# A change to a kernel

A Trainium2 kernel in raw Bass. Each change is traced through the code before it is run; then its result is given, and at the end why.

## The inputs

From the reference program:

~~~python
D_MODEL = 1024
BATCH = 1
SEQ = 1024
DEPTH = 1
DEC_BATCH = 8
DEC_SEQ = 8
PAST_LEN = 1024
PAGE_SIZE = 128
MIX_WIDTH = D_MODEL
LRU_WIDTH = MIX_WIDTH // 2
LRU_BLOCKS = 8
LRU_BLOCK = LRU_WIDTH // LRU_BLOCKS
CONV_WIDTH = 4
LRU_C = 8.0
ATTN_HEADS = 8
HEAD_DIM = (MIX_WIDTH - LRU_WIDTH) // ATTN_HEADS
KV_HEADS = 2
GROUP = ATTN_HEADS // KV_HEADS
WINDOW = 128
ROPE_THETA = 10000.0
N_MEM = 256
X_HEADS = 4
X_HEAD_DIM = D_MODEL // X_HEADS
D_FF = 2816
EPS = 1e-6
Q_WIDTH = ATTN_HEADS * HEAD_DIM
KV_WIDTH = KV_HEADS * HEAD_DIM
IN_COLS = 2 * LRU_WIDTH + Q_WIDTH + 2 * KV_WIDTH
kernel_name = 'hymba_rglru_swa_macaron_memxattn_step'
~~~

The reference program's inputs, by name, type and shape:

~~~text
x_prompt: float32 [1, 1024, 1024]
x_sample: float32 [8, 8, 1024]
mem_prompt: float32 [1, 256, 1024]
cache_mem_k: float32 [1, 8, 256, 4, 256]
cache_mem_v: float32 [1, 8, 256, 4, 256]
cache_swa_k: float32 [1, 8, 128, 2, 64]
cache_swa_v: float32 [1, 8, 128, 2, 64]
state_conv: float32 [1, 8, 3, 512]
state_lru_h: float32 [1, 8, 512]
g_ffn1: float32 [1, 1024]
w1_gate: float32 [1, 1024, 2816]
w1_up: float32 [1, 1024, 2816]
w1_down: float32 [1, 2816, 1024]
g_mix: float32 [1, 1024]
w_in: float32 [1, 1024, 1792]
conv_w: float32 [1, 4, 512]
conv_b: float32 [1, 512]
w_a: float32 [1, 8, 64, 64]
b_a: float32 [1, 512]
w_i: float32 [1, 8, 64, 64]
b_i: float32 [1, 512]
lam: float32 [1, 512]
sink: float32 [1, 8]
g_lru_out: float32 [1, 512]
g_attn_out: float32 [1, 512]
w_out: float32 [1, 1024, 1024]
g_xattn: float32 [1, 1024]
g_mem: float32 [1, 1024]
w_cq: float32 [1, 1024, 1024]
w_ck: float32 [1, 1024, 1024]
w_cv: float32 [1, 1024, 1024]
w_co: float32 [1, 1024, 1024]
g_ffn2: float32 [1, 1024]
w2_gate: float32 [1, 1024, 2816]
w2_up: float32 [1, 1024, 2816]
w2_down: float32 [1, 2816, 1024]
g_final: float32 [1024]
~~~

## The kernel

This version passes the check below. Parts that the changes do not touch are left out, as marked.

~~~python
from contextlib import ExitStack
import numpy as np
import concourse.bass as bass
from concourse import mybir
F32 = mybir.dt.float32
F32R = mybir.dt.float32r
ALU = mybir.AluOpType
ACT = mybir.ActivationFunctionType
AX_X = mybir.AxisListType.X
P = 128
D = 1024
KT = D // P
SEQ = 1024
NS, LS = 8, 8
TS = NS * LS
T = TS + SEQ
FF = 2816
FT = FF // P
FI = FT // 2
LRU = 512
LT = LRU // P
HD = 64
NH = 8
WIN = 128
NB = SEQ // WIN
KVH = 2
GRP = NH // KVH
NM = 256
# ... lines 29 to 34 stand in the diff
NC = len(CH)
HALVES = [(0, T // 2), (T // 2, T // 2)]
M_U, M_G, M_Q, M_K, M_V = 0, 4, 8, 12, 13
DOWN_BANKS = (6, 7, 0, 3, 1, 4, 2, 5)
COLS = {}
# ... lines 40 to 43 left out
    COLS[_name] = (_n, _w)
    _n += _w
NCST = _n
SM_CP, SM_CS, SM_HP, SM_HS = 0, LT * 3, LT * 3 + LT * NS * 3, LT * 3 + LT * NS * 3 + LT
NSM = SM_HS + LT * NS
PAIR_IN, PAIR_KV, PAIR_OUT, PAIR_CQ, PAIR_CO, PAIRS = 0, 7, 15, 19, 23, 27
GROUPS = [(PAIR_IN, PAIR_KV, 0, NC), (PAIR_KV, PAIR_OUT, 7 * NC, 0), (PAIR_OUT, PAIRS, 7 * NC, NC)]
NORMS = ("ffn1", "mix", "lru", "mem", "attn", "xattn", "ffn2", "final")
_SQUARES = {"lru": 2 * LT, "mem": 1, "attn": 2 * LT}
SQ0 = {k: sum(_SQUARES.get(j, 2 * KT) for j in NORMS[:n]) for n, k in enumerate(NORMS)}
SUM0 = {k: sum(1 if j == "mem" else NC for j in NORMS[:n]) for n, k in enumerate(NORMS)}
# ... lines 55 to 58 left out
    def __init__(self, eng, sem, base=0):
        self.eng, self.sem, self.base, self.n = eng, sem, base, 0
# ... lines 61 to 66 left out
def build(nc, t_in, t_out):
    ctx = ExitStack()
    with ctx:
        def sem(name):
            return ctx.enter_context(nc.semaphore(name))
# ... lines 72 to 77 left out
        ROW = 4 * T
# ... lines 79 to 87 left out
        rstd = at("rstd", [P, T], RS0)
# ... lines 89 to 94 left out
        cst = at("cst", [P, NCST], C0)
# ... lines 96 to 99 left out
        acc = at("acc", [P, T], ACC0)
        sq = at("sq", [P, T], ACC0 + ROW)
# ... lines 102 to 111 left out
        mix = at("mix", [P, IN_T, T], P0)
# ... lines 113 to 118 left out
        mem_raw = at("mem_raw", [P, KT, NM], P0 + M_G * ROW + 8192)
        lru_rstd = at("lru_rstd", [P, T], P0 + IN_T * ROW)
# ... lines 121 to 141 left out
        memn_hi = here("memn_hi", [P, KT, NM], F32R)
        memn_lo = here("memn_lo", [P, KT, NM], F32R)
# ... lines 144 to 154 left out
        xq = at("xq", [P, KT, T], P0 + 33792)
# ... lines 156 to 165 left out
        y_s = here("y_s", [P, NM])
        ck_T = [here(f"ck_T{s}", [P, KT, NM]) for s in range(2)]
        cv_n = [here(f"cv_n{s}", [P, 2, D]) for s in range(2)]
        y = at("y", [P, KT, T], P0)
        ps = ctx.enter_context(nc.psum_tensor("ps", [P, 8, 512], F32))
# ... lines 171 to 184 stand in the diff
        ssq_mm, ssq_ev = sem("ssq_mm"), sem("ssq_ev")
        rms_done, rstd_done = sem("rms_done"), sem("rstd_done")
# ... lines 187 to 190 left out
        ffn = {"ffn1": ffn_sems("ffn1"), "ffn2": ffn_sems("ffn2")}
# ... lines 192 to 195 left out
        STAGES = ("in", "out", "cq", "co")
        g_ev = {k: sem(f"{k}_ev") for k in STAGES}
        conv_done = sem("conv_done")
        conv_back = sem("conv_back")
        gate_gelu = sem("gate_gelu")
# ... lines 201 to 207 stand in the diff
        lru_s = sem("lru_s")
        lru_y = sem("lru_y")
# ... lines 210 to 223 stand in the diff
        s_rot_mm, s_rope, s_sc_mm, s_nmax, s_exp, s_p = (
            sem("s_rot_mm"), sem("s_rope"), sem("s_sc_mm"), sem("s_nmax"), sem("s_exp"), sem("s_p"))
        s_pt_mm, s_pt_ev, s_pv_mm, s_o_ev = sem("s_pt_mm"), sem("s_pt_ev"), sem("s_pv_mm"), sem("s_o_ev")
# ... lines 227 to 237 stand in the diff
            return t_in["w_plain"][s, p, :, :, :]
        @block.sync
        def _(sp):
# ... lines 241 to 266 left out
            sp.dma_start(cst[:, :], t_in["cst"]).then_inc(cst_in, 16)
# ... lines 268 to 277 left out
            sp.wait_ge(g_ev["in"], 6 + 3)
            sp.dma_start(bd[:, :, :, :], t_in["bd"]).then_inc(bd_in, 16)
            load_pairs(3, PAIR_KV)
            sp.wait_ge(lru_y, LT)
            sp.dma_start(mem_raw[:, :, :], t_in["mem"]).then_inc(mem_in, 16)
            load_pairs(PAIR_KV, PAIR_KV + 1)
            sp.wait_ge(w_mm[1], groups_before(PAIR_KV))
            for dst, src in ((rotm, "rotm"), (rope_cos, "cos"), (rope_sin, "sin"), (ident, "ident")):
                sp.dma_start(dst[:, :], t_in[src]).then_inc(rope_tab, 16)
            sp.dma_start(masks[:, :, :], t_in["masks"]).then_inc(swa_tab, 16)
            sp.wait_ge(lru_normed, LT)
            sp.wait_ge(mem_normed, 1)
# ... lines 290 to 303 left out
            with sp.Fori(1, NS // 2) as i:
                for s in range(2):
                    sp.wait_ge(x_sc_mm, i * 2 + (s - 1))
                    load_keys(i * 2 + s, s)
                    sp.wait_ge(y_mm, i * 2 + (s - 1))
# ... lines 309 to 311 left out
            sp.wait_ge(act_lo_done, SPLIT0["co"] + NC * KT)
# ... lines 313 to 317 left out
        def _(pool):
# ... lines 319 to 364 left out
            pool.wait_ge(rstd_done, SUM0["lru"] + NC)
            for ct in range(LT):
                pool.tensor_tensor(mix[:, M_U + ct, :], mix[:, M_U + ct, :], lru_rstd[:, :], ALU.mult)\
                    .then_inc(lru_normed, 1)
            for s in range(2):
                pool.wait_ge(mem_mm, 1 + s)
                split_plain(s, PAIR_KV + 1)
            with pool.Fori(1, NB // 2) as i:
                for s in range(2):
                    pool.wait_ge(mem_mm, i * 4)
                    split_plain(s, i * 2 + PAIR_KV)
                for s in range(2):
                    pool.wait_ge(mem_mm, i * 4 + (1 + s))
                    split_plain(s, i * 2 + (PAIR_KV + 1))
            for s in range(2):
                pool.wait_ge(mem_mm, 2 * NB)
                split_plain(s, PAIR_OUT)
            split_pairs(PAIR_OUT + 1, PAIRS, PAIR_OUT, 7 * NC)
            f = ffn["ffn2"]
            pool.wait_ge(w_mm[0], groups_before(PAIRS))
            pool.wait_ge(stored, 16 * 9)
# ... lines 386 to 391 stand in the diff
                ins = None
                for n, (wh, wl, ah, al) in enumerate(pairs):
# ... lines 394 to 398 left out
            def product(out, wh, wl, c, feed):
                o, n = CH[c]
                for k in range(KT):
                    if feed:
                        pe.wait_ge(act_lo_done, SPLIT0[feed] + c * KT + k + 1)
# ... lines 404 to 406 left out
            def sum_squares(key, chunks, adds, src=acc):
                pe.wait_ge(sq_used, SQ0[key] + adds)
                for c, (o, n) in enumerate(chunks):
                    if c >= 2:
# ... lines 411 to 417 stand in the diff
                    pe.wait_ge(f["gu_split"], t + 1)
                for c, (o, n) in enumerate(CH):
                    if taken:
                        taken(c)
                    product(ps[:, c, 0:n], w_hi[s], w_lo[s], c, feed).then_inc(f["gate_mm"], 1)
# ... lines 423 to 430 stand in the diff
                    m, c = (n_ % KT, n_ // KT) if by_chunk else divmod(n_, NC)
                    bank = DOWN_BANKS[n_ % 8]
                    o, n = CH[c]
# ... lines 434 to 437 left out
                        pe.wait_ge(f["gate_ev" if bank < 3 else "up_ev"], t_before * NC + bank % 3 + 1)
# ... lines 439 to 445 stand in the diff
                        pe.wait_ge(f["up_ev"], t * NC + c + 1)
                    return taken
                def after_down(j):
                    def taken(c):
                        at_ = max(DOWN_BANKS.index(c), DOWN_BANKS.index(3 + c))
# ... lines 451 to 457 stand in the diff
                    down(f, i - 1, i * 2)
                    gu(f, i * 2 + 1, 1, taken=after_down(i - 1))
                down(f, FI - 1, FT - 1, by_chunk)
            def tile(stage, p, s, n0, feed=None):
                pe.wait_ge(w_split[s], p + 1)
                for c, (o, n) in enumerate(CH):
                    pe.wait_ge(g_ev[stage], n0 + c + 1)
                    ins = product(ps[:, 3 * s + c, 0:n], w_hi[s], w_lo[s], c, feed)
                    ins.then_inc(w_mm[s], 1)
            def plain(stage, pair0, pairs, feed, norm=None):
                tile(stage, pair0, 0, 0, feed=feed)
                if norm:
                    sum_squares(norm, CH, 2 * KT)
                tile(stage, pair0, 1, NC)
                with pe.Fori(1, pairs) as i:
# ... lines 473 to 479 stand in the diff
                    pe.wait_ge(bd_in, 16)
                    pe.wait_ge(ssq_ev, SUM0["mix"] + NC)
                for j in range(2 * NC):
                    n_ = ct * 2 * NC + j
                    o, n = CH[j % NC]
# ... lines 485 to 488 left out
            plain("in", PAIR_IN, 4, "mix", norm="mix")
            for m in range(8, IN_T):
                if m < 8 + LT:
                    lru_gates(m - 8)
                tile("in", m // 2, m % 2, m * NC)
                if m == IN_T - 2:
                    sum_squares("lru", CH, 2 * LT)
                    pe.wait_ge(ssq_ev, SUM0["lru"] + NC)
            sum_squares("mem", [(0, NM)], 1, sq)
            pe.wait_ge(ssq_ev, SUM0["mem"] + 1)
            pe.wait_ge(g_ev["in"], 6 + 3 * IN_T)
            pe.wait_ge(rope_tab, 64)
            def blk(b):
                return bass.ds(b * WIN + TS, WIN)
            def rotate(b):
                if not (isinstance(b, int) and b == 0):
                    pe.wait_ge(rot_ev, b)
                if not isinstance(b, int) or b > 1:
                    pe.wait_ge(o_ev, b - 1)
                    pe.wait_ge(vt_ev, b - 1)
                    pe.wait_ge(kv_ev, b * 2 - 3)
                pe.matmul(ps[:, 6, :], rotm[:, :], mix[:, M_Q:M_Q + GRP, blk(b)], start=True, stop=True)
                pe.matmul(ps[:, 7, 0:WIN], rotm[:, :], mix[:, M_K, blk(b)], start=True, stop=True)\
                  .then_inc(rot_mm, 1)
            def scores(b):
                pe.wait_ge(rope_done, b + 1)
                pe.wait_ge(sc_taken, b + 1)
# ... lines 516 to 521 left out
                ins.then_inc(sc_mm, 1)
            def turn_v(b):
                pe.wait_ge(v_st, b + 1)
                pe.wait_ge(kv_ev, b * 2 + 1)
                pe.transpose(ps[:, 7, WIN:2 * WIN], v_b[:, :], ident[:, :]).then_inc(vt_mm, 1)
# ... lines 527 to 539 left out
            def memory_tile(b, s, j):
                for slot in ((j,) if s == 0 else (0, 1)):
                    pe.wait_ge(w_split[slot], b + (PAIR_KV + 1))
                pe.wait_ge(kv_ev, b * 2 + j + 1)
# ... lines 544 to 552 left out
                ins.then_inc(mem_mm, 1)
            def block_step(b, s, more=True, rot=True):
                if more:
                    scores(b + 1)
                pe.wait_ge(p_done, b + 1)
# ... lines 558 to 561 left out
                pe.wait_ge(vt_ev, b + 1)
                if rot:
                    pe.wait_ge(rot_ev, b + 3)
# ... lines 565 to 584 left out
            def sample_scores():
                pe.wait_ge(kvc_in, 48)
                pe.wait_ge(s_rope, 1)
                pe.wait_ge(sc_taken, NB + 1)
                for b in range(NS):
                    for kv in range(KVH):
                        r = slice(kv * HD, kv * HD + HD)
                        q = qs_r[r, b, :, :]
                        out = ps[32 * (b % 4):32 * (b % 4) + 32, (b // 4) * 2 + kv, 0:WIN + LS]
                        pe.matmul(out[:, 0:WIN], q, kc_T[r, b, :], start=True, stop=True)
                        ins = pe.matmul(out[:, WIN:WIN + LS], q, ks_r[r, b * LS:(b + 1) * LS], start=True, stop=True)
                ins.then_inc(s_sc_mm, 1)
            rotate(0)
            scores(0)
            rotate(1)
            pe.wait_ge(rot_ev, 2)
            turn_v(0)
            pe.wait_ge(memn_lo_done, 1)
            with pe.Fori(0, NB // 2 - 1) as i:
# ... lines 604 to 622 left out
            ins.then_inc(s_pv_mm, 1)
            sum_squares("attn", CH, 2 * LT)
            plain("out", PAIR_OUT, 4, "cat")
# ... lines 626 to 638 stand in the diff
                        ins = pe.matmul(ps[32 * h:32 * h + 32, 2, 0:NM], qs_b[:, 2 * h + d, :],
                                        ck_T[s][:, 2 * h + d, :], start=(d == 0), stop=(d == 1))
                ins.then_inc(x_sc_mm, 1)
            def back():
# ... lines 643 to 649 stand in the diff
                    for mt in range(2):
# ... lines 651 to 656 stand in the diff
                for mt in range(2):
                    ins = pe.transpose(ps[:, 5, mt * P:(mt + 1) * P], ys_m[s][:, mt * P:(mt + 1) * P], x_id[:, :])
                ins.then_inc(x_pt_mm, 1)
            def x_weigh(b, half, s):
                pe.wait_ge(x_pt_ev, b + 2)
                pe.wait_ge(cv_in[s], half * 16 + 16)
# ... lines 663 to 666 left out
                ins.then_inc(y_mm, 1)
                pe.wait_ge(x_o_ev, b + 1)
# ... lines 669 to 671 left out
                                        mem_v[:, mt, kt * P:(kt + 1) * P], xp_T[:, mt, kt // 2, :],
                                        start=(mt == 0), stop=(mt == 1))
# ... lines 674 to 683 stand in the diff
                x_step(i * 2, i, 0)
                x_step(i * 2 + 1, i, 1)
            x_step(NB - 2, NB // 2 - 1, 0)
            x_step(NB - 1, NB // 2 - 1, 1, more=False)
# ... lines 688 to 694 stand in the diff
            def squares(key, tiles, src, ready):
                for m in range(tiles):
                    square(key, m, src(m), ready)
            def square(key, m, src, ready):
                ready(m)
                for h, (o, n) in enumerate(HALVES):
                    if not (isinstance(m, int) and m == 0):
                        act.wait_ge(sq_used, m * 2 + (SQ0[key] + h - 1))
                    act.activation(sq[:, o:o + n], src[:, o:o + n], ACT.Square).then_inc(sq_done, 1)
            def rms(key, chunks=CH, of=rstd):
# ... lines 705 to 715 stand in the diff
                for c, (o, n) in enumerate(CH):
                    act.wait_ge(f["gate_ev"], t * NC + c + 1)
# ... lines 718 to 720 left out
                for c, (o, n) in enumerate(CH):
                    act.wait_ge(f["hid_f"], t * NC + c + 1)
                    act.activation(hid_hi[s][:, o:o + n], hid_t[:, o:o + n], ACT.Copy).then_inc(f["hid_hi"], 1)
            def lru_parameters():
                act.wait_ge(lru_sp, 1)
                act.activation(lrup[:, 2, :], lrup[:, 2, :], ACT.Exp, scale=-1.0).then_inc(lru_sp, 1)
            def ffn_layer(f, between=lambda: None):
                ffn_tile(f, 0, 0, None)
                ffn_tile(f, 1, 1, None)
                between()
                with act.Fori(1, FI) as i:
                    ffn_tile(f, i * 2, 0, i * (NC * KT))
                    ffn_tile(f, i * 2 + 1, 1, i * (NC * KT))
            def x_tile(k):
                return x[:, k, :]
            act.wait_ge(cst_in, 16)
            hi_parts("ffn1", x_tile, "g_ffn1", ready=lambda c: act.wait_ge(x_in[c], 16))
            squares("ffn1", KT, x_tile, lambda m: None)
            rms("ffn1")
            ffn_layer(ffn["ffn1"], lru_parameters)
            hi_parts("mix", x_tile, "g_mix",
                     ready=lambda c: act.wait_ge(ffn["ffn1"]["dn_ev"], 8 + (FI - 1) * NC * KT + KT * (c + 1)))
            squares("mix", KT, x_tile, lambda m: None)
            rms("mix")
            for ct in range(LT):
                act.wait_ge(conv_done, ct + 1)
                act.activation(mix[:, M_U + ct, :], t_conv[:, :], ACT.Copy).then_inc(conv_back, 1)
            for ct in range(LT):
# ... lines 749 to 758 left out
                act.activation(t_conv[:, :], t_a[:, :], ACT.Tanh, scale=lrup[:, 6, ct:ct + 1]).then_inc(lru_th, 1)
                act.activation(t_a[:, :], t_a[:, :], ACT.Exp, scale=lrup[:, 7, ct:ct + 1]).then_inc(lru_a, 1)
                act.wait_ge(lru_q, ct + 1)
                act.activation(t_conv[:, :], t_conv[:, :], ACT.Sqrt).then_inc(lru_s, 1)
                if ct == 0:
                    act.wait_ge(g_ev["in"], 6 + 8 * NC)
                    act.activation(mix[:, M_G:M_G + LT, :], mix[:, M_G:M_G + LT, :], ACT.Gelu_apprx_tanh)\
                       .then_inc(gate_gelu, 1)
            act.wait_ge(lru_y, LT)
# ... lines 768 to 770 left out
            act.activation(mem_sq[:, :, :], mem_raw[:, :, :], ACT.Square).then_inc(sq_done, 1)
            rms("lru", of=lru_rstd)
            rms("mem", [(0, NM)], of=acc)
            act.wait_ge(mem_normed, 1)
            act.wait_ge(w_mm[1], groups_before(PAIR_KV))
            act.activation(memn_hi[:, :, :], mem_raw[:, :, :], ACT.Copy).then_inc(memn_hi_done, 1)
            def exps(b, s):
                act.wait_ge(nmax_done, b + 1)
                for h in range(NH):
                    act.activation(s_m[s][:, h, :], s_m[s][:, h, :], ACT.Exp, bias=st8[:, 1, h:h + 1],
                                   scale=HD ** -0.5, accum_out=st8[:, 4, h:h + 1])
                act.activation(st8[:, 3, :], st8[:, 2, :], ACT.Exp).then_inc(exp_done, 1)
            def take_v(b, s):
                act.wait_ge(vt_mm, b + 1)
                act.activation(v_n[s][:, :], ps[:, 7, WIN:2 * WIN], ACT.Copy).then_inc(vt_ev, 1)
# ... lines 786 to 800 left out
            act.wait_ge(rope_done, NB)
            act.wait_ge(vt_ev, NB)
# ... lines 803 to 805 left out
            act.activation(vs_n[:, :, :], ps[0:LS, 4:6, :], ACT.Copy).then_inc(s_pt_ev, 1)
# ... lines 807 to 820 left out
            act.activation(pcs_T[:, :, :], ps[:, 2, :], ACT.Copy).then_inc(s_pt_ev, 1)
            act.activation(pns_T[:, :, :], ps[0:LS, 3, :], ACT.Copy).then_inc(s_pt_ev, 1)
            def cat_tile(k):
                return mix[:, M_U + k, :] if k < LT else mix[:, M_Q + k - LT, :]
# ... lines 825 to 833 stand in the diff
                def ready(m):
                    act.wait_ge(g_ev[stage], m * NC + (6 + NC))
                for m in range(2):
                    square(key, m, x[:, m, :], ready)
                with act.Fori(2, KT) as m:
                    square(key, m, x[:, m, :], ready)
            plain_squares("out", "xattn")
            act.wait_ge(w_mm[1], groups_before(PAIR_CQ))
            hi_parts("xattn", x_tile, "g_xattn")
            rms("xattn")
            def x_exps(b, s):
                act.wait_ge(x_nmax, b + 1)
# ... lines 846 to 848 left out
                act.activation(ys_m[s][:, :], ps[:, 2, 0:NM], ACT.Exp, bias=yst[:, s * 4 + 1:s * 4 + 2],
                               scale=XD ** -0.5, accum_out=yst[:, s * 4 + 2:s * 4 + 3]).then_inc(x_exp, 1)
# ... lines 851 to 855 left out
            def x_step(b, s, more=True, after=True):
                act.wait_ge(x_turned, b + 1)
                act.activation(xp_T[:, :, :, :], ps[:, 3:5, :], ACT.Copy)
                act.wait_ge(x_pt_mm, b + 1)
                if after:
                    y_back(b - 1)
                act.activation(yp_T[:, :, :], ps[:, 5, 0:2 * P], ACT.Copy).then_inc(x_pt_ev, 1)
                if more:
                    x_exps(b + 1, 1 - s)
                act.wait_ge(y_mm, b + 1)
                act.activation(y_s[:, :], ps[:, 5, NM:2 * NM], ACT.Copy).then_inc(y_ev, 1)
            act.sem_inc(x_exp, 1)
            act.sem_inc(x_pt_ev, 1)
# ... lines 869 to 876 left out
            act.wait_ge(x_pt_mm, NB + 1)
            y_back(NB - 1).then_inc(y_ev, 1)
            act.wait_ge(y_ev, NB + 1)
            act.wait_ge(x_pv_mm, NB)
            act.wait_ge(x_o_ev, 1 + NB)
            hi_parts("co", lambda k: xq[:, k, :])
            plain_squares("co", "ffn2")
            act.wait_ge(w_mm[1], groups_before(PAIRS))
            hi_parts("ffn2", x_tile, "g_ffn2")
            rms("ffn2")
            act.wait_ge(stored, 16 * 9)
# ... lines 888 to 896 stand in the diff
        def _(dve):
            own = Steps(dve, dve_own)
            def take_out(out, src):
                return dve.tensor_scalar(out, src, 1.0, None, ALU.mult)
            def add_square(key, m):
                for h, (o, n) in enumerate(HALVES):
                    dve.wait_ge(sq_done, m * 2 + (SQ0[key] + h + 1))
                    if isinstance(m, int) and m == 0:
                        dve.tensor_copy(acc[:, o:o + n], sq[:, o:o + n]).then_inc(sq_used, 1)
                    else:
# ... lines 907 to 917 stand in the diff
                    if then or c == len(chunks) - 1:
# ... lines 919 to 928 stand in the diff
                            ins = dve.scalar_tensor_tensor(out=act_lo[:, k, o:o + n], in0=src(k)[:, o:o + n],
                                                           scalar=c_(gain, k), in1=hi, op0=ALU.mult,
                                                           op1=ALU.subtract)
                        else:
                            ins = dve.tensor_tensor(act_lo[:, k, o:o + n], src(k)[:, o:o + n], hi, ALU.subtract)
                        ins.then_inc(act_lo_done, 1)
            def ffn_gate(f, t, c):
                o, n = CH[c]
                dve.wait_ge(f["gate_mm"], t * NC + c + 1)
                dve.tensor_tensor(gate_t[:, o:o + n], ps[:, c, 0:n], rstd[:, o:o + n], ALU.mult)\
                   .then_inc(f["gate_ev"], 1)
# ... lines 940 to 955 left out
            def ffn_lo(f, t, s):
                for c, (o, n) in enumerate(CH):
                    dve.wait_ge(f["hid_hi"], t * NC + c + 1)
                    dve.tensor_tensor(hid_lo[s][:, o:o + n], hid_t[:, o:o + n],
                                      hid_hi[s][:, o:o + n].bitcast(F32), ALU.subtract).then_inc(f["hid_lo"], 1)
            def ffn_take(f, j, m, c, n_):
                o, n = CH[c]
                dve.wait_ge(f["dn_mm"], j * (NC * KT) + (n_ + 1))
# ... lines 964 to 970 stand in the diff
                ffn_lo(f, 0, 0)
                ffn_hidden(f, 1)
                ffn_lo(f, 1, 1)
                between()
                with dve.Fori(1, FI) as i:
                    ffn_hidden(f, i * 2)
                    dve.wait_ge(f["dn_ev"], i * (NC * KT) + (8 - NC * KT))
                    for n_ in range(NC * KT):
                        ffn_take(f, i - 1, n_ // NC, n_ % NC, n_)
                    ffn_lo(f, i * 2, 0)
                    ffn_hidden(f, i * 2 + 1)
                    ffn_lo(f, i * 2 + 1, 1)
                dve.wait_ge(f["dn_ev"], (FI - 1) * NC * KT + 8)
            def x_tile(k):
                return x[:, k, :]
            def scaled_take(stage, s, p, dst, chunks=range(NC)):
                for c in chunks:
                    o, n = CH[c]
                    dve.wait_ge(w_mm[s], slot_groups(stage, p, c))
                    dve.tensor_tensor(dst[:, o:o + n], ps[:, 3 * s + c, 0:n], rstd[:, o:o + n], ALU.mult)\
                       .then_inc(g_ev[stage], 1)
# ... lines 992 to 996 left out
            lo_parts("ffn1", x_tile, "g_ffn1")
            for m in range(KT):
                add_square("ffn1", m)
            def lru_parameters():
# ... lines 1001 to 1014 left out
                own.done(dve.tensor_scalar(ser, ser, 16.0, None, ALU.mult))
# ... lines 1016 to 1021 stand in the diff
                    ffn_take(ffn["ffn1"], FI - 1, m, c, c * KT + m)
                dve.wait_ge(ffn["ffn1"]["dn_ev"], (FI - 1) * NC * KT + 8 + (c + 1) * KT)
                if c == NC - 1:
                    dve.sem_inc(g_ev["in"], 6)
# ... lines 1026 to 1032 stand in the diff
            own.base, own.n = own.base + own.n, 0
            dve.wait_ge(g_ev["in"], 6 + 4 * NC)
            for ct in range(LT):
# ... lines 1036 to 1081 left out
            for ct in range(LT):
                lru_gated(ct)
                if ct:
                    scaled_take("in", (ct - 1) % 2, (7 + ct) // 2, mix[:, 7 + ct, :])
                lru_scan(ct)
            scaled_take("in", 1, 5, mix[:, 11, :])
# ... lines 1088 to 1098 stand in the diff
            ins.then_inc(mem_normed, 1)
            scaled_take("in", 1, 6, mix[:, 13, :])
            dve.wait_ge(memn_hi_done, 1)
            dve.tensor_tensor(memn_lo[:, :, :], mem_raw[:, :, :], memn_hi[:, :, :].bitcast(F32), ALU.subtract)\
               .then_inc(memn_lo_done, 1)
            dve.memset(k_r[:, 1, :], 0.0)
            own.done(dve.memset(v_n[1][:, :], 0.0))
            own.done(dve.tensor_scalar(st8[:, 7, :], c_("sink", 0, NH), HD ** 0.5, None, ALU.mult))
            dve.sem_inc(sc_taken, 1)
            dve.sem_inc(o_ev, 1)
            dve.sem_inc(kv_ev, 1)
            dve.wait_ge(rope_tab, 64)
            def blk(b):
                return bass.ds(b * WIN + TS, WIN)
            def over(ap, n, w):
                return ap.unsqueeze(1).to_broadcast([P, n, w])
            def rope_read(b):
                sin = rope_sin[:, blk(b)]
                dve.wait_ge(rot_mm, b + 1)
                dve.tensor_tensor(rot_q[:, :, :], ps[:, 6, :].rearrange("p (g w) -> p g w", g=GRP),
                                  over(sin, GRP, WIN), ALU.mult)
                dve.tensor_tensor(rot_k[:, :], ps[:, 7, 0:WIN], sin, ALU.mult).then_inc(rot_ev, 1)
            def rope(b, s, steps):
# ... lines 1122 to 1124 left out
                dve.wait_ge(rot_ev, b + 1)
                dve.tensor_tensor(q_r[:, :, :], q_r[:, :, :], rot_q[:, :, :], ALU.add)
                dve.tensor_tensor(k_r[:, s, :], k_r[:, s, :], rot_k[:, :], ALU.add).then_inc(rope_done, 1)
            def add_mask(b, s, mask):
                dve.wait_ge(sc_mm, b + 1)
                dve.tensor_tensor(s_m[s][:, :, :], ps[:, 0:4, :].rearrange("p a (h w) -> p (a h) w", w=2 * WIN),
                                  over(mask, NH, 2 * WIN), ALU.add).then_inc(sc_taken, 1)
            def maxima(b, s, steps):
                dve.wait_ge(sc_taken, b + 2)
# ... lines 1134 to 1136 left out
                dve.tensor_tensor(st8[:, 2, :], st8[:, 1, :], c_("sink", 0, NH), ALU.add).then_inc(nmax_done, 1)
            def probabilities(b, s, steps):
                dve.wait_ge(exp_done, b + 1)
                steps.done(dve.tensor_tensor(st8[:, 5, :], st8[:, 3, :], st8[:, 4, :], ALU.add))
                steps.done(dve.reciprocal(st8[:, 6, :], st8[:, 5, :]))
                dve.tensor_tensor(s_m[s][:, :, :], s_m[s][:, :, :],
                                  st8[:, 6, :].unsqueeze(2).to_broadcast([P, NH, 2 * WIN]), ALU.mult)\
                   .then_inc(p_done, 1)
            def stage_v(b):
                if not (isinstance(b, int) and b == 0):
                    dve.wait_ge(vt_mm, b)
                take_out(v_b[:, :], mix[:, M_V, blk(b)]).then_inc(v_st, 1)
            ROPE_STEPS, SWA_STEPS = 1, 5
            def take_memory(b, s, j):
                dve.wait_ge(mem_mm, b * 2 + j + 1)
                if s == 0:
                    to = mem_kT[:, bass.ds(b + j, 1), :].squeeze(1)
                else:
                    to = mem_v[:, j, bass.ds(b * P - P, 2 * P)]
                take_out(to, ps[:, 7, 256:512]).then_inc(kv_ev, 1)
# ... lines 1157 to 1173 left out
                take_result(b)
            first = Steps(dve, swa_own, 0)
            rope_read(0)
            rope(0, 0, first)
            stage_v(0)
            dve.wait_ge(swa_tab, 16)
            add_mask(0, 0, masks[:, 0, :])
            maxima(0, 0, first)
            rope_read(1)
            rope(1, 1, first)
            probabilities(0, 0, first)
            with dve.Fori(0, NB // 2 - 1) as i:
                block_step(i * 2, 0)
                block_step(i * 2 + 1, 1)
            block_step(NB - 2, 0, rot=False)
            own.base, own.n = own.base + own.n, 0
# ... lines 1190 to 1209 left out
            dve.tensor_tensor(st8[:, 2, 0:4], st8[:, 1, 0:4], c_("sink_s", 0, 4), ALU.add).then_inc(s_nmax, 1)
# ... lines 1211 to 1217 left out
            dve.wait_ge(s_pv_mm, 1)
# ... lines 1219 to 1223 left out
            dve.sem_inc(g_ev["out"], 6)
            def cat_tile(k):
                return mix[:, M_U + k, :] if k < LT else mix[:, M_Q + k - LT, :]
            def attn_norm(c):
                o, n = CH[c]
                for ct in range(LT):
# ... lines 1230 to 1240 stand in the diff
                    for c, (o, n) in enumerate(CH):
                        dve.wait_ge(w_mm[s], slot_groups(stage, p, c))
                        dve.tensor_tensor(to[:, o:o + n], ps[:, 3 * s + c, 0:n], to[:, o:o + n], ALU.add)\
                           .then_inc(g_ev[stage], 1)
                    add_square(key, m)
# ... lines 1246 to 1250 left out
                dve.wait_ge(g_ev[stage], 6 + NC * KT)
# ... lines 1252 to 1258 stand in the diff
                    scaled_take("cq", s, i + PAIR_CQ, xq[:, bass.ds(i * 2 + s, 1), :].squeeze(1))
            dve.wait_ge(g_ev["cq"], 6 + NC * KT)
            def xcol(b):
                return bass.ds(b * P + TS, P)
            def x_stage(b):
                dve.tensor_copy(qs_b[:, :, :], xq[:, :, bass.ds(b * LS, 32)])
                dve.tensor_copy(xq_b[:, :, :], xq[:, :, xcol(b)]).then_inc(xq_st, 1)
            def x_soft(b, s, steps):
                dve.wait_ge(x_sc_mm, b + 1)
# ... lines 1268 to 1271 left out
                dve.tensor_scalar(yst[:, 4 * s + 1:4 * s + 2], yst[:, 4 * s:4 * s + 1], -(XD ** -0.5), None,
                                  ALU.mult).then_inc(x_nmax, 1)
            def x_norm(b, s, steps):
                dve.wait_ge(x_exp, b + 2)
# ... lines 1276 to 1279 left out
                dve.tensor_scalar(ys_m[s][:, :], ys_m[s][:, :], yst[:, 4 * s + 3:4 * s + 4], None, ALU.mult)\
                   .then_inc(x_p, 1)
            X_STEPS = 4
            def x_take(b):
                dve.wait_ge(x_pv_mm, b + 1)
                take_out(xq[:, :, xcol(b)], ps[:, 6:8, :].rearrange("p a (k w) -> p (a k) w", w=P))\
                    .then_inc(x_o_ev, 1)
# ... lines 1287 to 1294 left out
            dve.sem_inc(x_o_ev, 1)
# ... lines 1296 to 1304 left out
            x_step(NB - 1, 1, more=False)
            dve.wait_ge(x_o_ev, 1 + NB)
            dve.wait_ge(y_ev, NB + 1)
# ... lines 1308 to 1314 stand in the diff
                    ffn_take(ffn["ffn2"], FI - 1, m, c, m * NC + c)
                if m:
                    add_square("final", m - 1)
            add_square("final", KT - 1)
# ... lines 1319 to 1330 stand in the diff
}
def tables():
    half = HD // 2
    inv = (10000.0 ** (-np.arange(half) / half)).astype(np.float32)
    pos = np.concatenate([np.tile(1024 + np.arange(LS), NS), np.arange(SEQ)]).astype(np.float32)
    ang = np.tile(inv, P // half)[:, None] * pos[None, :]
# ... lines 1337 to 1347 left out
    tok, key = (np.arange(P) % LS)[:, None], np.arange(WIN + LS)[None, :]
# ... lines 1349 to 1388 left out
        "g_cat": per_tile(np.concatenate([a["g_lru_out"][0], a["g_attn_out"][0][perm]])),
        "g_final": per_tile(a["g_final"]),
# ... lines 1391 to 1431 left out
~~~

## The check

Each version is built for the chip and then run in the instruction-level simulator with its race detector on. The run must end, and the outputs must be finite and agree with the reference within bounds. A version can fail by a data race, a semaphore race, a deadlock, NaN or inf, wrong values, a read of memory that it has not written, or a refusal by the build. The simulator fills memory that was never written with NaN and refuses most reads of bytes that still belong to an earlier tile. The race detector takes semaphore waits and drains, with what follows from them, as order. Queue order serves between TensorE's matmuls and transposes, except in the row-tile case below; on another engine it does not order a compute instruction's write after an earlier compute instruction's read, whatever the distance. It also counts as data races, when nothing orders them, two engines on one PSUM bank and 32-partition quadrant, reads included; two matmuls from different row tiles of one tiling mode into one bank and quadrant; and two Pool instructions in which different Q7 cores both read or both write the same 16 partitions, the cores being counted from each operand's start partition. A wait on an engine's compute instruction covers its earlier compute instructions. Most reads of SBUF or PSUM bytes last written under another tensor's name are refused, padding included.

## Change 1, to the kernel above

~~~diff
--- before.py
+++ after.py
@@ -29,6 +29,7 @@
 XH = 4
 XD = D // XH
 EPS = 1e-6
+YT = 6
 IN_T = (2 * LRU + NH * HD + 2 * KVH * HD) // P
 NEG = -1.0e30
 CH = [(0, 364), (364, 362), (726, 362)]
@@ -171,14 +172,11 @@
         def c_(name, j=0, n=1):
             o, w = COLS[name]
             return cst[:, o + j:o + j + n]
-        def cd(name, j):
-            return cst[:, bass.ds(j + COLS[name][0], 1)]
         cst_in = sem("cst_in")
         bd_in = sem("bd_in")
         x_in = [sem(f"x_in{c}") for c in range(NC)]
         ones_set = sem("ones_set")
         dve_own = sem("dve_own")
-        act_own = sem("act_own")
         act_hi_done, act_lo_done = sem("act_hi_done"), sem("act_lo_done")
         memn_hi_done, memn_lo_done = sem("memn_hi_done"), sem("memn_lo_done")
         sq_done, sq_used = sem("sq_done"), sem("sq_used")
@@ -201,7 +199,6 @@
         lru_sp = sem("lru_sp")
         lru_mm = sem("lru_mm")
         lru_ev = sem("lru_ev")
-        lru_r = sem("lru_r")
         lru_th = sem("lru_th")
         lru_a = sem("lru_a")
         lru_q = sem("lru_q")
@@ -210,14 +207,14 @@
         lru_normed, mem_normed, attn_normed = sem("lru_normed"), sem("mem_normed"), sem("attn_normed")
         swa_tab = sem("swa_tab")
         rope_tab = sem("rope_tab")
-        rot_mm, rope_done = sem("rot_mm"), sem("rope_done")
-        sc_mm, sc_taken, nmax_done, exp_done, p_done = (
-            sem("sc_mm"), sem("sc_taken"), sem("nmax_done"), sem("exp_done"), sem("p_done"))
+        rot_mm, rot_ev = sem("rot_mm"), sem("rot_ev")
+        rope_done = sem("rope_done")
+        sc_mm, sc_taken = sem("sc_mm"), sem("sc_taken")
+        nmax_done, exp_done, p_done = sem("nmax_done"), sem("exp_done"), sem("p_done")
         pt_mm, pt_ev = sem("pt_mm"), sem("pt_ev")
-        vt_mm, vt_ev = sem("vt_mm"), sem("vt_ev")
+        v_st, vt_mm, vt_ev = sem("v_st"), sem("vt_mm"), sem("vt_ev")
         pv_mm, o_ev = sem("pv_mm"), sem("o_ev")
-        kv_ev = sem("kv_ev")
-        rot_ev, v_st, mem_mm = sem("rot_ev"), sem("v_st"), sem("mem_mm")
+        mem_mm, kv_ev = sem("mem_mm"), sem("kv_ev")
         swa_own = sem("swa_own")
         mem_in = sem("mem_in")
         kvc_in = sem("kvc_in")
@@ -227,11 +224,13 @@
         x_tab = sem("x_tab")
         ck_in = [sem(f"ck_in{s}") for s in range(2)]
         cv_in = [sem(f"cv_in{s}") for s in range(2)]
-        x_turned, y_mm, y_ev = sem("x_turned"), sem("y_mm"), sem("y_ev")
-        xq_st, x_sc_mm, x_nmax, x_exp, x_p = sem("xq_st"), sem("x_sc_mm"), sem("x_nmax"), sem("x_exp"), sem("x_p")
-        x_pt_mm, x_pt_ev, x_pv_mm, x_o_ev, x_own = (
-            sem("x_pt_mm"), sem("x_pt_ev"), sem("x_pv_mm"), sem("x_o_ev"), sem("x_own"))
-        y_done = sem("y_done")
+        xq_st = sem("xq_st")
+        x_sc_mm, x_nmax, x_exp, x_p = sem("x_sc_mm"), sem("x_nmax"), sem("x_exp"), sem("x_p")
+        x_turned = sem("x_turned")
+        x_pt_mm, x_pt_ev = sem("x_pt_mm"), sem("x_pt_ev")
+        y_mm, y_ev = sem("y_mm"), sem("y_ev")
+        x_pv_mm, x_o_ev, x_own = sem("x_pv_mm"), sem("x_o_ev"), sem("x_own")
+        y_done, y_gain, y_pool = sem("y_done"), sem("y_gain"), sem("y_pool")
         stored = sem("stored")
         block = ctx.enter_context(nc.Block())
         def pair_src(s, p):
@@ -386,6 +385,12 @@
             split_gu(f, 0, 0)
             pool.wait_ge(w_mm[1], groups_before(PAIRS))
             split_ffn(f)
+            pool.wait_ge(y_gain, KT - YT)
+            for c, (o, n) in enumerate(CH):
+                pool.wait_ge(rstd_done, SUM0["final"] + c + 1)
+                for m in range(YT, KT):
+                    ins = pool.tensor_tensor(y[:, m, o:o + n], y[:, m, o:o + n], rstd[:, o:o + n], ALU.mult)
+                ins.then_inc(y_pool, 1)
         @block.tensor
         def _(pe):
             def three(out, pairs, first, last):
@@ -411,7 +416,7 @@
                         pe.wait_ge(ssq_ev, SUM0[key] + c - 1)
                     pe.matmul(ps[:, 6 + c % 2, 0:n], ones[:, :], src[:, o:o + n], start=True, stop=True)\
                       .then_inc(ssq_mm, 1)
-            def gu(f, t, s, feed=None, taken=None, norm=None):
+            def gu(f, t, s, feed=None, taken=None, norm=(None, None)):
                 if feed:
                     pe.wait_ge(f["pool_own"], 2)
                 else:
@@ -423,8 +428,8 @@
                     if feed and c == 0:
                         pe.wait_ge(f["gu_split"], t + 1)
                     product(ps[:, 3 + c, 0:n], up_hi[s], up_lo[s], c, None).then_inc(f["up_mm"], 1)
-                if norm:
-                    sum_squares(norm, CH, 2 * KT)
+                    if c == norm[1]:
+                        sum_squares(norm[0], CH, 2 * KT)
             def down(f, j, t_before, by_chunk=False):
                 pe.wait_ge(f["dn_split"], j + 1)
                 for n_ in range(KT * NC):
@@ -439,7 +444,7 @@
                     three(ps[:, bank, 0:n], [(dn_hi[s][:, m, :], dn_lo[s][:, m, :], hid_hi[s][:, o:o + n],
                                               hid_lo[s][:, o:o + n]) for s in range(2)], True, True)\
                         .then_inc(f["dn_mm"], 1)
-            def ffn_layer(f, key, before, by_chunk=False):
+            def ffn_layer(f, key, before, norm_at, by_chunk=False):
                 def after_gu(t):
                     def taken(c):
                         pe.wait_ge(f["gate_ev"], t * NC + c + 1)
@@ -451,7 +456,7 @@
                         pe.wait_ge(f["dn_ev"], j * (NC * KT) + (NC * KT - 8) + at_ + 1 + 8)
                     return taken
                 before()
-                gu(f, 0, 0, feed=key, norm=key)
+                gu(f, 0, 0, feed=key, norm=(key, norm_at))
                 gu(f, 1, 1, taken=after_gu(0))
                 with pe.Fori(1, FI) as i:
                     gu(f, i * 2, 0, taken=after_gu(i * 2 - 1))
@@ -473,7 +478,7 @@
                     for s in range(2):
                         tile(stage, i + pair0, s, i * (2 * NC) + s * NC)
             pe.wait_ge(ones_set, 1)
-            ffn_layer(ffn["ffn1"], "ffn1", lambda: None, by_chunk=True)
+            ffn_layer(ffn["ffn1"], "ffn1", lambda: None, norm_at=2, by_chunk=True)
             def lru_gates(ct):
                 pe.wait_ge(conv_back, ct + 1)
                 if ct == 0:
@@ -626,13 +631,14 @@
             plain("cq", PAIR_CQ, 4, "xattn", norm="xattn")
             pe.wait_ge(x_tab, 16)
             pe.wait_ge(g_ev["cq"], 6 + NC * KT)
-            def x_scores(b, half, s):
+            def x_scores(b):
                 pe.wait_ge(xq_st, b + 1)
                 pe.wait_ge(x_exp, b + 1)
                 for h in range(XH):
                     for d in range(2):
                         pe.matmul(ps[:, h // 2, (h % 2) * NM:(h % 2 + 1) * NM], xq_b[:, 2 * h + d, :],
                                   mem_kT[:, 2 * h + d, :], start=(d == 0), stop=(d == 1))
+            def y_scores(b, half, s):
                 pe.wait_ge(ck_in[s], half * 16 + 16)
                 for h in range(XH):
                     for d in range(2):
@@ -643,7 +649,7 @@
                 for d in range(2):
                     ins = pe.transpose(ps[:, 5, NM + d * P:NM + (d + 1) * P], y_s[:, d * P:(d + 1) * P], x_id[:, :])
                 return ins
-            def x_turn(b, s, after=True):
+            def x_turn(b, s):
                 pe.wait_ge(x_p, b + 1)
                 pe.wait_ge(x_pt_ev, b + 1)
                 for h in range(XH):
@@ -651,6 +657,7 @@
                         ins = pe.transpose(ps[:, 3 + mt, h * P:(h + 1) * P], xs_m[s][:, h, mt * P:(mt + 1) * P],
                                            x_id[:, :])
                 ins.then_inc(x_turned, 1)
+            def y_turn(b, s, after=True):
                 if after:
                     pe.wait_ge(y_ev, b)
                     back()
@@ -674,10 +681,14 @@
                 ins.then_inc(x_pv_mm, 1)
             def x_step(b, half, s, more=True, after=True):
                 if more:
-                    x_scores(b + 1, half + s, 1 - s)
-                x_turn(b, s, after)
+                    x_scores(b + 1)
+                x_turn(b, s)
+                if more:
+                    y_scores(b + 1, half + s, 1 - s)
+                y_turn(b, s, after)
                 x_weigh(b, half, s)
-            x_scores(0, 0, 0)
+            x_scores(0)
+            y_scores(0, 0, 0)
             x_step(0, 0, 0, after=False)
             x_step(1, 0, 1)
             with pe.Fori(1, NB // 2 - 1) as i:
@@ -688,7 +699,7 @@
             pe.wait_ge(y_ev, NB)
             back().then_inc(x_pt_mm, 1)
             plain("co", PAIR_CO, 4, "co")
-            ffn_layer(ffn["ffn2"], "ffn2", lambda: pe.wait_ge(g_ev["co"], 6 + NC * KT))
+            ffn_layer(ffn["ffn2"], "ffn2", lambda: pe.wait_ge(g_ev["co"], 6 + NC * KT), norm_at=1)
             sum_squares("final", CH, 2 * KT)
         @block.scalar
         def _(act):
@@ -705,11 +716,12 @@
                 for c, (o, n) in enumerate(chunks):
                     act.wait_ge(ssq_ev, SUM0[key] + c + 1)
                     act.activation(of[:, o:o + n], of[:, o:o + n], ACT.Sqrt).then_inc(rms_done, 1)
-            def hi_parts(key, src, gain=None, ready=None):
-                for c, (o, n) in enumerate(CH):
+            def hi_parts(key, src, gain=None, ready=None, chunks=range(NC), tiles=range(KT)):
+                for c in chunks:
+                    o, n = CH[c]
                     if ready:
                         ready(c)
-                    for k in range(KT):
+                    for k in tiles:
                         act.activation(act_hi[:, k, o:o + n], src(k)[:, o:o + n], ACT.Copy,
                                        scale=c_(gain, k) if gain else 1.0).then_inc(act_hi_done, 1)
             def ffn_tile(f, t, s, down_done):
@@ -825,9 +837,14 @@
             act.wait_ge(s_o_ev, 1)
             act.wait_ge(stored, 16 * 7)
             squares("attn", LT, lambda m: mix[:, M_Q + m, :], lambda m: None)
+            act.wait_ge(lru_normed, LT)
+            act.wait_ge(s_pv_mm, 1)
+            hi_parts("cat", cat_tile, "g_cat", chunks=[0], tiles=range(LT))
             rms("attn")
-            act.wait_ge(lru_normed, LT)
-            hi_parts("cat", cat_tile, "g_cat", ready=lambda c: act.wait_ge(attn_normed, c + 1))
+            for c in range(NC):
+                hi_parts("cat", cat_tile, "g_cat", lambda c: act.wait_ge(attn_normed, c + 1), [c], range(LT, KT))
+                if c < NC - 1:
+                    hi_parts("cat", cat_tile, "g_cat", chunks=[c + 1], tiles=range(LT))
             act.dma_start(t_out["mem_k"], mem_kT[:, :, :]).then_inc(stored, 16)
             act.dma_start(t_out["mem_v"], mem_v[:, :, :]).then_inc(stored, 16)
             def plain_squares(stage, key):
@@ -888,9 +905,12 @@
             ffn_layer(ffn["ffn2"])
             squares("final", KT, x_tile,
                     lambda m: act.wait_ge(ffn["ffn2"]["dn_ev"], 8 + (FI - 1) * NC * KT + NC * (m + 1)))
+            for m in range(YT, KT):
+                act.activation(y[:, m, :], x[:, m, :], ACT.Copy, scale=c_("g_final", m)).then_inc(y_gain, 1)
             rms("final")
             for c, (o, n) in enumerate(CH):
                 act.wait_ge(y_done, c + 1)
+                act.wait_ge(y_pool, c + 1)
                 act.dma_start(t_out["y"][:, :, o:o + n], y[:, :, o:o + n]).then_inc(stored, 16)
             act.wait_ge(stored, 16 * (9 + NC))
         @block.vector
@@ -907,11 +927,12 @@
                         dve.wait_ge(sq_used, m * 2 + (SQ0[key] + h - 1))
                         dve.tensor_tensor(acc[:, o:o + n], acc[:, o:o + n], sq[:, o:o + n], ALU.add)\
                            .then_inc(sq_used, 1)
-            def inverse_rms(key, width, chunks=CH, then=None, to=rstd):
+            def mean_squares(key, width, chunks=CH, to=rstd):
                 for c, (o, n) in enumerate(chunks):
                     dve.wait_ge(ssq_mm, SUM0[key] + c + 1)
                     dve.tensor_scalar(to[:, o:o + n], ps[:, 6 + c % 2, 0:n], 1.0 / width, EPS, ALU.mult, ALU.add)\
                        .then_inc(ssq_ev, 1)
+            def inverse_rms(key, chunks=CH, then=None, to=rstd):
                 for c, (o, n) in enumerate(chunks):
                     dve.wait_ge(rms_done, SUM0[key] + c + 1)
                     dve.reciprocal(to[:, o:o + n], to[:, o:o + n]).then_inc(rstd_done, 1)
@@ -919,10 +940,10 @@
                         dve.wait_ge(rstd_done, SUM0[key] + c + 1)
                     if then:
                         then(c)
-            def lo_parts(key, src, gain=None, chunks=range(NC)):
+            def lo_parts(key, src, gain=None, chunks=range(NC), tiles=range(KT)):
                 for c in chunks:
                     o, n = CH[c]
-                    for k in range(KT):
+                    for k in tiles:
                         dve.wait_ge(act_hi_done, SPLIT0[key] + c * KT + k + 1)
                         hi = act_hi[:, k, o:o + n].bitcast(F32)
                         if gain:
@@ -964,7 +985,7 @@
                 dve.scalar_tensor_tensor(out=x[:, m, o:o + n], in0=ps[:, DOWN_BANKS[n_ % 8], 0:n], scalar=0.5,
                                          in1=x[:, m, o:o + n], op0=ALU.mult, op1=ALU.add).then_inc(f["dn_ev"], 1)
             def ffn_layer(f, key, between=lambda: None):
-                inverse_rms(key, D, then=lambda c: ffn_gate(f, 0, c))
+                inverse_rms(key, then=lambda c: ffn_gate(f, 0, c))
                 dve.sem_inc(f["dn_ev"], 8)
                 for c in range(NC):
                     ffn_up(f, 0, c)
@@ -1016,6 +1037,7 @@
                 own.done(dve.tensor_scalar(neg, neg, 0.0, 8.0, ALU.max, ALU.mult))
                 own.done(dve.tensor_tensor(lrup[:, 6, :], ser, neg, ALU.add))
                 own.done(dve.tensor_scalar(lrup[:, 7, :], lrup[:, 6, :], -1.0, None, ALU.mult))
+            mean_squares("ffn1", D)
             ffn_layer(ffn["ffn1"], "ffn1", lru_parameters)
             for c in range(NC):
                 for m in range(KT):
@@ -1026,7 +1048,8 @@
                 lo_parts("mix", x_tile, "g_mix", [c])
             for m in range(KT):
                 add_square("mix", m)
-            inverse_rms("mix", D, then=lambda c: scaled_take("in", 0, 0, mix[:, 0, :], [c]))
+            mean_squares("mix", D)
+            inverse_rms("mix", then=lambda c: scaled_take("in", 0, 0, mix[:, 0, :], [c]))
             scaled_take("in", 1, 0, mix[:, 1, :])
             for m in (2, 3):
                 scaled_take("in", m % 2, 1, mix[:, m, :])
@@ -1088,11 +1111,13 @@
             for ct in range(LT):
                 add_square("lru", ct)
             scaled_take("in", 0, 6, mix[:, 12, :])
-            inverse_rms("lru", LRU, to=lru_rstd)
+            mean_squares("lru", LRU, to=lru_rstd)
+            inverse_rms("lru", to=lru_rstd)
             dve.wait_ge(sq_done, SQ0["mem"] + 1)
             dve.tensor_reduce(sq[:, 0:NM], mem_sq[:, :, :].rearrange("p k t -> p t k"), AX_X, ALU.add)\
                .then_inc(sq_used, 1)
-            inverse_rms("mem", D, [(0, NM)], to=acc)
+            mean_squares("mem", D, [(0, NM)], to=acc)
+            inverse_rms("mem", [(0, NM)], to=acc)
             for k in range(KT):
                 ins = dve.scalar_tensor_tensor(out=mem_raw[:, k, :], in0=mem_raw[:, k, :], scalar=c_("g_mem", k),
                                                in1=acc[:, 0:NM], op0=ALU.mult, op1=ALU.mult)
@@ -1230,11 +1255,12 @@
                     ins = dve.tensor_tensor(mix[:, M_Q + ct, o:o + n], mix[:, M_Q + ct, o:o + n], rstd[:, o:o + n],
                                             ALU.mult)
                 ins.then_inc(attn_normed, 1)
-                if c:
-                    lo_parts("cat", cat_tile, "g_cat", [c - 1])
-            inverse_rms("attn", LRU, then=attn_norm)
-            dve.wait_ge(attn_normed, NC)
-            lo_parts("cat", cat_tile, "g_cat", [NC - 1])
+                lo_parts("cat", cat_tile, "g_cat", [c], range(LT, KT))
+                if c < NC - 1:
+                    lo_parts("cat", cat_tile, "g_cat", [c + 1], range(LT))
+            mean_squares("attn", LRU)
+            lo_parts("cat", cat_tile, "g_cat", [0], range(LT))
+            inverse_rms("attn", then=attn_norm)
             def plain_residual(stage, pair0, key):
                 def take(m, p, s):
                     to = x[:, m, :] if isinstance(m, int) else x[:, bass.ds(m, 1), :].squeeze(1)
@@ -1252,7 +1278,8 @@
             plain_residual("out", PAIR_OUT, "xattn")
             dve.sem_inc(g_ev["cq"], 6)
             lo_parts("xattn", x_tile, "g_xattn")
-            inverse_rms("xattn", D, then=lambda c: scaled_take("cq", 0, PAIR_CQ, xq[:, 0, :], [c]))
+            mean_squares("xattn", D)
+            inverse_rms("xattn", then=lambda c: scaled_take("cq", 0, PAIR_CQ, xq[:, 0, :], [c]))
             scaled_take("cq", 1, PAIR_CQ, xq[:, 1, :])
             with dve.Fori(1, KT // 2) as i:
                 for s in range(2):
@@ -1308,7 +1335,9 @@
             dve.sem_inc(g_ev["co"], 6)
             lo_parts("co", lambda k: xq[:, k, :])
             plain_residual("co", PAIR_CO, "ffn2")
-            lo_parts("ffn2", x_tile, "g_ffn2")
+            lo_parts("ffn2", x_tile, "g_ffn2", [0, 1])
+            mean_squares("ffn2", D)
+            lo_parts("ffn2", x_tile, "g_ffn2", [2])
             ffn_layer(ffn["ffn2"], "ffn2")
             for m in range(KT):
                 for c in range(NC):
@@ -1319,12 +1348,13 @@
             dve.wait_ge(ffn["ffn2"]["dn_ev"], FI * NC * KT + 8)
             def result(c):
                 o, n = CH[c]
-                for m in range(KT):
+                for m in range(YT):
                     ins = dve.scalar_tensor_tensor(out=y[:, m, o:o + n], in0=x[:, m, o:o + n],
                                                    scalar=c_("g_final", m), in1=rstd[:, o:o + n], op0=ALU.mult,
                                                    op1=ALU.mult)
                 ins.then_inc(y_done, 1)
-            inverse_rms("final", D, then=result)
+            mean_squares("final", D)
+            inverse_rms("final", then=result)
 _OUTS = {
     "y": (P, KT, T), "mem_k": (P, KT, NM), "mem_v": (P, 2, D), "k_prompt": (P, WIN), "v_prompt": (P, KVH * HD),
     "k_sample": (P, NS, WIN), "v_sample": (WIN, NS, KVH * HD), "small": (P, NSM),
~~~

### Trace

1. Hunks in order.
- `YT = 6`; `cd`, `act_own`, `lru_r` removed; other semaphores are redeclared under the same names; new `y_gain`, `y_pool`.
- Pool: tail multiplies `y[:, 6..7]` by `rstd`.
- PE `gu`: `sum_squares` moves inside the chunk loop at `c == norm[1]`; 2 for ffn1, 1 for ffn2; banks 6, 7.
- PE: `x_scores` loses its sample half to `y_scores` (bank 2), and `x_turn` loses its sample half to `y_turn` (bank 5); `x_step` reorders them.
- ACT: `hi_parts` takes chunks and tiles; "cat" is split by tile halves; `y[:, 6..7]` gets x times gain; stores also wait `y_pool`.
- DVE: `inverse_rms` splits into `mean_squares` and `inverse_rms`; `lo_parts` takes tiles; "cat" and ffn2 are reordered; `result` covers tiles 0..5.

2. Do the removed names have users? None is printed. `rot_ev`, `v_st`, `mem_mm`, `vt_mm`, `y_mm` and the x family are all declared again. Left-out lines are not shown using `cd`, `act_own` or `lru_r`, and nothing more can be said of them.

3. Does each norm still get both halves of the split? Callers of `inverse_rms`: ffn1 and ffn2 through `ffn_layer`, mix, lru, mem, attn, xattn, final. Each has one `mean_squares` ahead: ffn1 just before `ffn_layer`, ffn2 between two `lo_parts`, the others directly above or nearly so. Widths and `to` match: lru to `lru_rstd` with LRU, mem to `acc` with its chunk list. The old function already ran all `ssq_ev` chunks before the first reciprocal, so six of them issue the same sequence as before.

4. `gu` for ffn2. The loop body is gate c, then up c. With `norm_at=1` PE runs gate0, up0, gate1, up1, three sums, gate2, up2. Gate 0 and 1 need `act_lo_done` up to SPLIT0+16; DVE gives that with `lo_parts(..., [0, 1])`, then stands in `mean_squares` for `ssq_mm`. Sums 0 and 1 go to banks 6 and 7; sum 2 waits `ssq_ev` SUM0+1, which DVE's first evacuation gives. DVE then does chunk 2 (counts 17..24) and gate2 proceeds. Is there a ring through ACT? `hi_parts("ffn2")` comes before `rms("ffn2")`, so all 24 `act_hi_done` arrive without `ssq_ev`. No ring on the printed lines. For t = 1 and later, `norm=(None, None)` and `c == None` is never true.

5. Does the earlier ffn2 `mean_squares` overwrite `rstd` too soon? The last readers were DVE's cq takes, and `dve.wait_ge(g_ev["cq"], 6 + NC * KT)` covers them. While DVE reads bank 6 or 7, PE's following work is gate2 and up2 in banks 2 and 5. No shared bank.

6. "cat" order. ACT: chunk 0 tiles 0..3 (counts 1..4), rms, chunk 0 tiles 4..7 (5..8), chunk 1 tiles 0..3 (9..12), chunk 1 tiles 4..7 (13..16), chunk 2 tiles 0..3 (17..20), then 21..24. The DVE wait is c*KT + k + 1, and its order is the same: `[0], range(LT)`, then in `attn_norm(c)` the upper half of c and the lower half of c+1. PE's `act_lo_done` waits run in the same count order. Positional arguments match: ready, `[c]`, `range(LT, KT)`.

7. Deadlock in "cat"? DVE's first lower-half split needs ACT's 4 high parts, which need only `lru_normed` (Pool, earlier) and `s_pv_mm`. DVE has already evacuated all sums, so PE is not held. ACT then runs all three square roots, DVE takes reciprocal 0, `attn_norm(0)` increments `attn_normed`, and ACT proceeds. At c = 2 both skip the next lower half. It closes.

8. "cat" hazards. The lower tiles are Pool's writes of `mix[:, M_U + ct]`; ACT waits `lru_normed` LT, and DVE inherits that through `act_hi_done`. The upper tiles are DVE's in-place normalisation; ACT waits `attn_normed`, and DVE's read follows `act_hi_done`, so its own write is complete. Could early `act_hi` bytes still belong to attention scratch? The layout is left out; PE readers are covered by `s_pv_mm`, DVE's by the `sq_used` waits in `squares`, the stores by `stored` 16*7. DVE's `act_lo` write follows ACT's increment and so inherits these.

9. Memory cross-attention. In step b PE does x_scores(b+1), x_turn(b), y_scores(b+1), y_turn(b), x_weigh(b). `x_sc_mm` now comes after `pe.wait_ge(x_p, b + 1)`. `x_norm(b)` waits `x_exp` b+2, which with the seed of 1 means exps of block b, not b+1. So the data do not make a ring. If DVE ran x_soft(b+1) before x_norm(b), one would arise; the body of DVE's `x_step` is left out. `x_scores(b+1)` itself waits for the same exps(b), so the natural first DVE work is x_norm(b).

10. Banks and buffers there. Bank 2 is rewritten after `x_exp`, which is incremented by the sample exponent reading bank 2. `qs_b` and `ck_T` are released by `x_sc_mm`, still on the last sample matmul, covering the x matmuls too. Banks 3 and 4 wait `x_pt_ev` b+1 as before; bank 5 still follows that wait and `y_ev` b. Keys: key 2 needs `x_sc_mm` 1, given before step 0. Key 3 needs the loader past `y_mm` 1, given in step 0, while PE wants key 3 in step 2. At the last step, more=False, only turns and weigh run. All fine.

11. Final output. ACT's `y[:, 6]` and `y[:, 7]` come earlier than any old write of y. Who still uses those bytes? y spans 8*4352 = 34816 bytes from P0, overlapping the start of `xq` at P0+33792, and lies within the 14 tiles of `mix`, so it is not acc, sq, rstd, x or cst, all used while mix was live. The last square's wait, at m = 7, is dn_ev 8 + (FI-1)*24 + 24 = FI*24 + 8, every take. That means every down matmul is complete, and behind it every split, hidden tile and weight load. Old stores are covered by `stored` 16*9. PE's remaining sums read only acc.

12. Pool tail: `y_gain` reaches KT - YT = 2, and `rstd_done` SUM0+c+1 follows DVE's reciprocal of chunk c. The operands are all SBUF from partition 0, so each core keeps its own 16 partitions. DVE also reads rstd; nothing writes it later. `y_pool` on m = 7 covers m = 6. ACT waits `y_done` and `y_pool` c+1 before storing chunk c, so all 8 tiles are written. x*g*rstd is the same product. ACT's two copies precede rms, and nothing earlier depends on Pool: no ring. A [P, 1] scale on ACTIVATE is legal by the Trainium skill's ScalarE page.

13. Weighing: no fault found on printed lines. The riskiest new access is ACT's early write of y over old scratch, closed by the dn_ev wait at m = 7. The residual doubt is DVE's unprinted `x_step` order and the unprinted addresses. The forecast is a pass.

Verdict before the run: it passes the check (chance of passing: 86 in 100).

### Result

The version passed the check.

## Why change 1 passed

A near version deadlocked:

~~~text
DeadlockException: Deadlock detected!
simulate(): machine quiescent with 17 timeline(s) still parked — deadlock:
  core 0 I-273: parked on SemWait { wait: SyncWait { sync_type: semaphore, id: 173, ant_name: Some("lru_normed"), wait_mode: sem_ge_imm, wait_value: Some(4), wait_reg: None }, receive_overhead_ns: 0 }
  core 0 I-2840: parked on SemWait { wait: SyncWait { sync_type: semaphore, id: 192, ant_name: Some("rot_ev"), wait_mode: sem_ge_imm, wait_value: Some(2), wait_reg: None }, receive_overhead_ns: 12 }
[cut]
~~~

From that version to this one (the hunks that bear on the fault; 7 others are left out):

~~~diff
--- before.py
+++ after.py
@@ -1116,8 +1113,18 @@
             scaled_take("in", 0, 6, mix[:, 12, :])
             mean_squares("lru", LRU, to=lru_rstd)
+            inverse_rms("lru", to=lru_rstd)
             dve.wait_ge(sq_done, SQ0["mem"] + 1)
             dve.tensor_reduce(sq[:, 0:NM], mem_sq[:, :, :].rearrange("p k t -> p t k"), AX_X, ALU.add)\
                .then_inc(sq_used, 1)
+            mean_squares("mem", D, [(0, NM)], to=acc)
+            inverse_rms("mem", [(0, NM)], to=acc)
+            for k in range(KT):
+                ins = dve.scalar_tensor_tensor(out=mem_raw[:, k, :], in0=mem_raw[:, k, :], scalar=c_("g_mem", k),
+                                               in1=acc[:, 0:NM], op0=ALU.mult, op1=ALU.mult)
+            ins.then_inc(mem_normed, 1)
             scaled_take("in", 1, 6, mix[:, 13, :])
+            dve.wait_ge(memn_hi_done, 1)
+            dve.tensor_tensor(memn_lo[:, :, :], mem_raw[:, :, :], memn_hi[:, :, :].bitcast(F32), ALU.subtract)\
+               .then_inc(memn_lo_done, 1)
             dve.memset(k_r[:, 1, :], 0.0)
             own.done(dve.memset(v_n[1][:, :], 0.0))
@@ -1195,20 +1202,10 @@
             rope(0, 0, first)
             stage_v(0)
-            mean_squares("mem", D, [(0, NM)], to=acc)
-            inverse_rms("mem", [(0, NM)], to=acc)
-            for k in range(KT):
-                ins = dve.scalar_tensor_tensor(out=mem_raw[:, k, :], in0=mem_raw[:, k, :], scalar=c_("g_mem", k),
-                                               in1=acc[:, 0:NM], op0=ALU.mult, op1=ALU.mult)
-            ins.then_inc(mem_normed, 1)
             dve.wait_ge(swa_tab, 16)
             add_mask(0, 0, masks[:, 0, :])
             maxima(0, 0, first)
-            dve.wait_ge(memn_hi_done, 1)
-            dve.tensor_tensor(memn_lo[:, :, :], mem_raw[:, :, :], memn_hi[:, :, :].bitcast(F32), ALU.subtract)\
-               .then_inc(memn_lo_done, 1)
             rope_read(1)
             rope(1, 1, first)
             probabilities(0, 0, first)
-            inverse_rms("lru", to=lru_rstd)
             with dve.Fori(0, NB // 2 - 1) as i:
                 block_step(i * 2, 0)
~~~

The fragile place is the split of `inverse_rms`. All norms share `rstd_done`, and each waits for an absolute count, `SUM0[key] + c + 1`, so reciprocals must be issued in `NORMS` order. From the code, `SUM0["lru"]` is 6 and `SUM0["mem"]` is 9.

In this version `inverse_rms("lru", to=lru_rstd)` stands before `inverse_rms("mem", [(0, NM)], to=acc)`. The count goes to 9, then 10, and mem's closing `dve.wait_ge(rstd_done, SUM0[key] + c + 1)` is met.

The near version put lru's reciprocals after `probabilities(0, 0, first)`, behind mem's. Mem's one reciprocal brought the count only to 7 while DVE waited for 10; the three missing increments lay further down DVE's own queue. So `rope_read(1)` never ran, which fits the park on `rot_ev` at 2, as in `pe.wait_ge(rot_ev, 2)`. Pool waits for `SUM0["lru"] + NC` = 9 before it multiplies by `lru_rstd`, which fits the park on `lru_normed` at 4. The printed message shows only these two waits; DVE's own falls in the cut part, so that it is the root is read from the code. The deciding rule, a count met only by increments issued in the same order, comes from the code.

The simulator pass shows nothing about a chip; not run there.

The trace in hindsight. The forecast was right. Step 11's words that PE's remaining sums "read only acc" leave out `ones[:, :]`, which the same matmul reads and which earlier sums read while `mix` was live.

Step 3 decided this place: it found a `mean_squares` for every norm and the same issue sequence for six of them, lru and mem included. It did not say why the order matters, namely that `rstd_done` must stand at 9 before mem waits for 10. Recounting confirms `act_lo_done` 16 in step 4, the "cat" counts 1 to 24 in step 6, and 34816 bytes and `FI*24 + 8` in step 11.

Step 9 rested on DVE's left-out `x_step` body, and steps 8 and 11 partly on unprinted addresses. The pass settles those doubts for the simulator.

To carry over. When a helper that waits for absolute counts on a semaphore shared by several keys is split or moved, check that every engine still issues the increments in the order of the count table, above all where a wait sits on the same queue as the missing increments.
